# A change to a kernel

A Trainium2 kernel in Tile. Each change is traced through the code before it is run; then its result is given, and at the end why.

## The inputs

From the reference program:

~~~python
D_MODEL = 1024
BATCH = 1
SEQ = 256
DEPTH = 2
N_CONV_LAYERS = DEPTH // 2
N_MLA_LAYERS = DEPTH - N_CONV_LAYERS
CONV_WIDTH = 3
V_HEAD_DIM = 128
N_HEADS = D_MODEL // V_HEAD_DIM
QK_NOPE_DIM = 128
QK_ROPE_DIM = 64
KV_LORA_RANK = D_MODEL // 4
Q_LORA_RANK = 3 * D_MODEL // 8
D_FF = -(-8 * D_MODEL // (3 * 256)) * 256
ROPE_THETA = 10000.0
RMS_EPS = 1e-6
Q_BLOCK = 128
DEPTH_2 = 1
CHUNK = 64
LEFT_CHUNKS = 8
A_HEADS = 8
A_HEAD_DIM = 64
A_WIDTH = A_HEADS * A_HEAD_DIM
REL_CLIP = 128
B_HEADS = 4
B_HEAD_DIM = 128
B_WIDTH = B_HEADS * B_HEAD_DIM
CONV_K = 4
PEER_HEADS = 8
N_KEYS = 128
N_EXPERTS = N_KEYS * N_KEYS
PEER_TOPK = 16
D_KEY = 256
PEER_BLOCK = 128
EPS = 1e-6
IN_SIZES = [A_WIDTH, A_WIDTH, A_WIDTH, 2 * B_WIDTH, B_WIDTH, B_WIDTH, B_HEADS, B_HEADS, D_MODEL, D_MODEL]
IN_COLS = sum(IN_SIZES)
_drawn_inputs = setup_inputs
def setup_inputs(seed=0):
    out = dict(first_inputs(seed))
    for name, value in second_inputs(seed + 1).items():
        if name != "x":
            out[name + "_2"] = value
    return out
def setup_inputs(seed=0):
    import zlib
    import numpy as np
    out = dict(_drawn_inputs(seed))
    spreads = {}
    factors = {'conv_ffn_norm_g': 5.12,
     'kv_norm_g': 8.0,
     'kv_latent_norm_g': 8.0,
     'mla_norm_g': 8.0,
     'mla_q_norm_g': 8.0,
     'mla_ffn_norm_g': 5.635,
     'b_ada_2': 3.042,
     'norm1_g_2': 8.0,
     'conv_b_2': 200.0,
     'b_igate_2': 64.0,
     'rel_bias_2': 8.0,
     'mlstm_norm_g_2': 29.341,
     'norm2_g_2': 21.28,
     'final_g_2': 21.281}
    for name, (base, spread) in spreads.items():
        noise = np.random.default_rng([zlib.crc32(name.encode()), seed]).standard_normal(out[name].shape)
        drawn = base * np.exp(spread * noise) if base else spread * noise
        out[name] = __import__('jax').numpy.asarray(drawn.astype(out[name].dtype))
    for name, factor in factors.items():
        out[name] = (out[name] * factor).astype(out[name].dtype)
    return out
~~~

## The kernel

This version passes the check below. Parts that the changes do not touch are left out, as marked.

~~~python
import math
from contextlib import ExitStack, contextmanager
import numpy as np
import concourse.bass as bass
import concourse.tile as tile
from concourse import mybir
from concourse._compat import with_exitstack
F32 = mybir.dt.float32
F32R = mybir.dt.float32r
BF = mybir.dt.bfloat16
I32 = mybir.dt.int32
U32 = mybir.dt.uint32
# ... lines 13 to 16 left out
P = 128
TC = dict(schedule_with_timeline_sim=True)
D = 1024
KD = D // P
T = 256
NT = T // P
# ... lines 23 to 25 left out
ROPE_HALF = 32
NOPE, PE_DIM, VD, HEADS = 128, 64, 128, 8
# ... lines 28 to 30 left out
CH = 2048
HC = 1024
LAG = 5
C_ID, C_TRI, C_TRIU, C_IOTA, C_FREQ, C_PHASE = 0, 128, 256, 384, 512, 576
# ... lines 35 to 45 left out
def bcast_rows(ap, n, offset=0):
    return bass.AP(tensor=ap.tensor, offset=ap.offset + offset, ap=[[0, P], [1, n]])
@with_exitstack
def tile_kernel(ctx, tc, A, out, taps=None):
# ... lines 50 to 52 left out
    persist = ctx.enter_context(tc.tile_pool(name="persist", bufs=1))
    small = ctx.enter_context(tc.tile_pool(name="small", bufs=4))
    xpool = ctx.enter_context(tc.tile_pool(name="xpool", bufs=1))
    strm = ctx.enter_context(tc.tile_pool(name="strm", bufs=3))
# ... lines 57 to 62 left out
    def mmps(side=None):
        if side is None:
            turn[0] += 1
            side = turn[0] % turn[1] == 0
        if side:
            return psum.tile([P, 512], F32, name="mb", tag="mb", bufs=2)
        return psum.tile([P, 512], F32, name="mm", tag="mm", bufs=6)
    def accps():
        return psum.tile([P, 512], F32, name="acc", tag="mm", bufs=6)
    @contextmanager
    def prio(d):
        p = tc.cur_priority
        tc.cur_priority = max(0, p + d)
        try:
            yield
        finally:
            tc.cur_priority = p
    def in_order():
        return tc.manual_schedule(engines={mybir.EngineType.PE})
    cst = persist.tile([P, C_END], F32)
    nc.sync.dma_start(cst, A["consts"])
    ident = cst[:, C_ID:C_ID + P]
    tri = cst[:, C_TRI:C_TRI + P]
    triu = cst[:, C_TRIU:C_TRIU + P]
    iota = cst[:, C_IOTA:C_IOTA + P]
    ones = persist.tile([P, P], F32)
    nc.vector.memset(ones, 1.0)
    minus_half = persist.tile([P, 8], F32)
    nc.vector.memset(minus_half, -0.5)
    def chunk_halves(src, F=CH, side=False, bufs=3):
        pool, sfx = (side, "2") if side else (strm, "")
        raw = pool.tile([P, CH], F32, name="raw" + sfx, tag="raw" + sfx, bufs=3 if side else 2)
        nc.sync.dma_start(raw[:, :F], src)
        for a in range(0, F, HC):
            n = min(HC, F - a)
            hi = pool.tile([P, HC], F32R, name="whi" + sfx, tag="whi" + sfx, bufs=bufs)
            lo = pool.tile([P, HC], F32R, name="wlo" + sfx, tag="wlo" + sfx, bufs=bufs)
            nc.scalar.activation(hi[:, :n], raw[:, a:a + n], AF.Copy)
            nc.vector.tensor_sub(lo[:, :n], raw[:, a:a + n], hi[:, :n])
            yield hi, lo
    def split(hi, lo, src):
        nc.scalar.activation(hi, src, AF.Copy)
        nc.vector.tensor_sub(lo, src, hi)
    def mm(ps, lhsT, rhs, start, stop):
        nc.tensor.matmul(ps, lhsT, rhs, start=start, stop=stop, skip_group_check=True)
    def ws3(ps, W, X, first=True, last=True, late=False):
        n = len(W)
        seq = []
        if late:
            seq += [(W[k][0], X[k][0]) for k in range(n)]
            seq += [(W[k][1], X[k][0]) for k in range(n)]
            seq += [(W[k][0], X[k][1]) for k in range(n)]
        else:
            for k in range(n):
                seq += [(W[k][0], X[k][0]), (W[k][0], X[k][1]), (W[k][1], X[k][0])]
        for i, (w, x) in enumerate(seq):
            mm(ps, w, x, first and i == 0, last and i == len(seq) - 1)
    def ts3(pss, xh, xl, wh, wl, first, last):
        J = len(pss)
        for j in range(J):
            mm(pss[j], xh, wh[j], first, False)
        for j in range(J):
# ... lines 125 to 136 stand in the diff
        nc.gpsimd.tensor_scalar(ms, ss, 1.0 / n, EPS, op0=ALU.mult, op1=ALU.add)
        r = small.tile([P, m], F32, name="rs", tag=f"rs{m}")
        nc.gpsimd.tensor_tensor(r, ms, minus_half[:, :m], op=ALU.pow)
        return r
    def rstd_of(src, n, junk):
        ss = small.tile([P, 1], F32, name="ss", tag="ss")
        nc.scalar.activation(junk[:, :n], src, AF.Square, accum_out=ss)
        return rsqrt(ss, n)
    def load_row(name, n, src=None):
        g = rows.tile([P, D], F32, name="grow", tag="grow", bufs=3)
        nc.gpsimd.dma_start(g[:, :n], src if src is not None else bcast_rows(A[name], n))
        return g[:, :n]
    def xn_tile():
        return rows.tile([P, D], F32, name="xn", tag="xn", bufs=2)
    def junk_tile():
        return rows.tile([P, D], BF, name="junk", tag="junk", bufs=2)
    def to_T(src, nk, hi, lo, tt):
        for k0 in range(0, nk, 4):
            g = min(4, nk - k0)
            ps = mmps()
            for i in range(g):
                nc.tensor.transpose(ps[:, i * P:(i + 1) * P], src[:, (k0 + i) * P:(k0 + i + 1) * P], ident)
            pv = ps[:, :g * P].rearrange("p (g t) -> p g t", g=g)
            split(hi[:, k0:k0 + g, tt * P:(tt + 1) * P], lo[:, k0:k0 + g, tt * P:(tt + 1) * P], pv)
    def xT_tiles(pool, nk, tag):
        hi = pool.tile([P, nk, T], F32R, name=tag + "h", tag=tag + "h")
        lo = pool.tile([P, nk, T], F32R, name=tag + "l", tag=tag + "l")
        return hi, lo
    def xlist(hi, lo, nk):
        return [(hi[:, k, :], lo[:, k, :]) for k in range(nk)]
# ... lines 167 to 172 stand in the diff
            s = hres[:, tt, j * 512:(j + 1) * 512]
            nc.vector.tensor_add(s, s, acc[tt][j])
    def acc4():
        turn[1] = 2
        return [[accps() for _ in range(2)] for _ in range(NT)]
    class OutProj:
        def __init__(self, name, n, pool, done, lag=3, bufs=3):
            self.name, self.n, self.pool, self.done, self.lag, self.bufs = name, n, pool, done, lag, bufs
            self.pend, self.got, self.acc = [], {}, None
        def weights(self, j):
            if j not in self.got:
                i = j // 2 * 2
                self.got[i], self.got[i + 1] = list(chunk_halves(A[self.name][i // 2], side=self.pool, bufs=self.bufs))
            return self.got[j]
        def one(self, j, yh, yl, tt):
            wh, wl = self.weights(j)
            s = slice(tt * P, (tt + 1) * P)
            ts3(self.acc[tt], yh[:, s], yl[:, s], [wh[:, :512], wh[:, 512:]], [wl[:, :512], wl[:, 512:]],
                j == 0, j == self.n - 1)
        def push(self, *item):
            self.pend.append(item)
            if len(self.pend) > self.lag:
                x = self.pend.pop(0)
                self.acc = self.acc or acc4()
                for tt in range(NT):
                    self.one(*x, tt)
        def finish(self):
            self.acc = self.acc or acc4()
            while len(self.pend) > self.lag:
                x = self.pend.pop(0)
                for tt in range(NT):
                    self.one(*x, tt)
            with in_order():
                for tt in range(NT):
                    for x in self.pend:
                        self.one(*x, tt)
            for tt in range(NT):
                self.done(self.acc, tt)
            turn[1] = 4
    def norm_T(g, hi, lo, rs=None, tiles=range(NT)):
        for tt in tiles:
            r = rs[tt] if rs else rstd_of(hres[:, tt, :], D, junk_tile())
            xn = xn_tile()
            for j in range(2):
                o = slice(j * 512, (j + 1) * 512)
                nc.vector.scalar_tensor_tensor(xn[:, o], hres[:, tt, o], r, g[:, o], op0=ALU.mult, op1=ALU.mult)
            to_T(xn, KD, hi, lo, tt)
    MOD = dram.tile([6, D], F32, name="mods")
    CS = []
    def ffn(wk, gname, w13, w2, extra=None):
        g = load_row(gname, D)
        hi, lo = xT_tiles(xpool, KD, "pT")
        X = xlist(hi, lo, KD)
        NF = D_FF // P
        proj = OutProj(w2, NF, wk, residual, lag=LAG, bufs=LAG + 1)
        Ws = [list(chunk_halves(A[w13][0])), list(chunk_halves(A[w13][1], side=wk, bufs=LAG + 1))]
        h2h = wk.tile([P, 2, T], F32R, name="h2h")
        h2l = wk.tile([P, 2, T], F32R, name="h2l")
        for tt in range(NT):
            s = slice(tt * P, (tt + 1) * P)
            with prio(-200 * (1 - tt)):
                norm_T(g, hi, lo, tiles=[tt])
            ps = mmps()
            for f in range(2):
                tile_first(ps[:, f * T:(f + 1) * T], hi, lo, s, Ws[f], T)
            pv = ps.rearrange("p (f c t) -> p f c t", f=2, c=2)
            sg = wk.tile([P, 2, P], F32, name="sg", tag="sg", bufs=2)
            nc.scalar.activation(sg, pv[:, :, 0], AF.Silu)
            hr = wk.tile([P, 2, P], F32, name="hr", tag="hr", bufs=2)
            nc.vector.tensor_mul(hr, pv[:, :, 1], sg)
            pt = mmps()
            for f in range(2):
                nc.tensor.transpose(pt[:, f * P:(f + 1) * P], hr[:, f, :], ident)
            split(h2h[:, :, s], h2l[:, :, s], pt[:, :T].rearrange("p (f t) -> p f t", f=2))
        for f in range(2):
            proj.push(f, h2h[:, f, :], h2l[:, f, :])
        for f in range(2, NF):
            ps = mmps()
            W = list(chunk_halves(A[w13][f]))
# ... lines 252 to 264 left out
            split(hh, hl, hr)
            proj.push(f, hh, hl)
            if extra:
                extra(f)
        proj.finish()
    def conv_mixer(wk):
        g = load_row("conv_norm_g", D)
        cw = wk.tile([P, KD, 3], F32)
        nc.gpsimd.dma_start(cw, A["conv_w"])
        hi, lo = xT_tiles(xpool, KD, "pT")
        norm_T(g, hi, lo)
        X = xlist(hi, lo, KD)
        halves = iter(h for c in range(12) for h in chunk_halves(A["conv_w_in"][c]))
        proj = OutProj("conv_w_out", KD, wk, residual, lag=LAG, bufs=LAG + 1)
        for j in range(KD):
            pa = mmps()
            pb = mmps()
            for c, o in ((1, pa[:, :T]), (2, pa[:, T:]), (0, pb[:, :T])):
                hw, lw = next(halves)
# ... lines 284 to 286 left out
            nc.scalar.activation(gc, pa[:, :T], AF.Copy)
# ... lines 288 to 298 left out
            split(yh, yl, y)
            proj.push(j, yh, yl)
        proj.finish()
    def ada(wk):
        c = wk.tile([P, KD], F32, name="cc", tag="cc")
        nc.gpsimd.dma_start(c, A["c_2"])
# ... lines 305 to 307 left out
        def step(i):
# ... lines 309 to 312 left out
            raw = wk.tile([P, CH], F32, name="raw2", tag="raw2", bufs=3)
            nc.sync.dma_start(raw, A["w_ada_2"][i])
            for h in range(2):
                k = 2 * q + h
                s = raw[:, h * HC:(h + 1) * HC]
# ... lines 318 to 322 left out
                return
            b = wk.tile([1, D], F32, name="badaj", tag="badaj", bufs=1)
            nc.gpsimd.dma_start(b, A["b_ada_2"][None, m * D:(m + 1) * D])
            r = wk.tile([1, D], F32, name="modr", tag="modr", bufs=1)
            for j in range(2):
                ps = mmps(True)
                mm(ps, ones, ac[:, j * 512:(j + 1) * 512], True, True)
                nc.vector.tensor_add(r[:, j * 512:(j + 1) * 512], ps[0:1, :], b[:, j * 512:(j + 1) * 512])
            if m in (1, 4):
                gn = wk.tile([1, D], F32, name="gmod", tag="gmod", bufs=1)
                nc.gpsimd.dma_start(gn, A["norm1_g_2" if m == 1 else "norm2_g_2"][None, :])
                nc.vector.scalar_tensor_tensor(r, r, 1.0, gn, op0=ALU.add, op1=ALU.mult)
            nc.gpsimd.dma_start(MOD[m:m + 1, :], r)
        return step
# ... lines 337 to 343 stand in the diff
        nc.vector.tensor_copy(pf, pos)
        for tt in range(NT):
            ang = wk.tile([P, ROPE_HALF], F32, name="ang", tag="ang", bufs=2)
            nc.vector.tensor_scalar(ang, cst[:, C_FREQ:C_FREQ + ROPE_HALF], pf[:, tt:tt + 1], None, op0=ALU.mult)
            n = wk.tile([P, ROPE_HALF], F32, name="rn", tag="rn", bufs=2)
            magic = 12582912.0
            nc.vector.tensor_scalar(n, ang, 1.0 / (2.0 * math.pi), magic, op0=ALU.mult, op1=ALU.add)
            nc.vector.tensor_scalar(n, n, magic, None, op0=ALU.subtract)
            c1 = 6.28125
            c2 = float(np.float32(2.0 * math.pi - c1))
            c2 = float((np.array([c2], np.float32).view(np.uint32) & np.uint32(0xFFFFF000)).view(np.float32)[0])
            c3 = 2.0 * math.pi - c1 - c2
            for cc in (c1, c2, c3):
                nc.vector.scalar_tensor_tensor(ang, n, -cc, ang, op0=ALU.mult, op1=ALU.add)
            nc.vector.tensor_scalar(ang, ang, math.pi, -math.pi, op0=ALU.min, op1=ALU.max)
            nc.scalar.activation(cs[:, tt, 1, :], ang, AF.Sin)
            ab = wk.tile([P, ROPE_HALF], F32, name="rab", tag="rab", bufs=2)
            nc.vector.scalar_tensor_tensor(ab, ang, -1.0, ang, op0=ALU.mult, op1=ALU.max)
            nc.vector.tensor_scalar(ab, ab, -1.0, math.pi / 2, op0=ALU.mult, op1=ALU.add)
            nc.scalar.activation(cs[:, tt, 0, :], ab, AF.Sin)
        return cs
    def apply_rope(wk, dst, src, cs, tt, nh):
        cos = cs[:, tt, 0:1, :].to_broadcast([P, nh, ROPE_HALF])
        sin = cs[:, tt, 1:2, :].to_broadcast([P, nh, ROPE_HALF])
        a = wk.tile([P, nh, ROPE_HALF], F32, name="rpa", tag="rpa", bufs=2)
        b = wk.tile([P, nh, ROPE_HALF], F32, name="rpb", tag="rpb", bufs=2)
        x1, x2 = src[:, :, :ROPE_HALF], src[:, :, ROPE_HALF:]
        nc.vector.tensor_mul(a, x1, cos)
        nc.vector.tensor_mul(b, x2, sin)
        nc.vector.tensor_sub(dst[:, :, :ROPE_HALF], a, b)
        a2 = wk.tile([P, nh, ROPE_HALF], F32, name="rpa", tag="rpa", bufs=2)
        b2 = wk.tile([P, nh, ROPE_HALF], F32, name="rpb", tag="rpb", bufs=2)
        nc.vector.tensor_mul(a2, x1, sin)
        nc.vector.tensor_mul(b2, x2, cos)
        nc.vector.tensor_add(dst[:, :, ROPE_HALF:], a2, b2)
    def softmax4(wk, src0, src1, scale):
# ... lines 380 to 395 left out
        nc.vector.tensor_tensor(p0, p0, rc[:, :4, None].to_broadcast([P, 4, P]), op=ALU.mult)
        nc.vector.tensor_tensor(p1, p1, rc[:, 4:, None].to_broadcast([P, 4, T]), op=ALU.mult)
        return p0, p1
    def probsT(wk, p0, p1):
        t = [mmps() for _ in range(3)]
        for h in range(4):
            o = slice(h * P, (h + 1) * P)
            nc.tensor.transpose(t[0][:, o], p0[:, h, :], ident)
            nc.tensor.transpose(t[1][:, o], p1[:, h, :P], ident)
            nc.tensor.transpose(t[2][:, o], p1[:, h, P:], ident)
        pT0 = wk.tile([P, 4, T], F32, name="pT0", tag="pT0", bufs=2)
        pT1 = wk.tile([P, 4, P], F32, name="pT1", tag="pT1", bufs=2)
        v = [x.rearrange("p (h t) -> p h t", h=4) for x in t]
        nc.scalar.activation(pT0[:, :, :P], v[0], AF.Copy)
        nc.vector.tensor_copy(pT0[:, :, P:], v[1])
        nc.scalar.activation(pT1, v[2], AF.Copy)
# ... lines 412 to 472 stand in the diff
            ps = mmps()
            for i in range(2):
# ... lines 475 to 494 stand in the diff
            for q in range(2):
                wh = strm.tile([P, HC], F32R, name="whi", tag="whi")
                wl = strm.tile([P, HC], F32R, name="wlo", tag="wlo")
                split(wh[:, :768], wl[:, :768], raw[:, q * 768:(q + 1) * 768])
                ps = mmps()
                for i in range(2):
                    ws3(ps[:, i * T:(i + 1) * T],
                        [(wh[:, k * 256 + i * P:k * 256 + (i + 1) * P], wl[:, k * 256 + i * P:k * 256 + (i + 1) * P])
# ... lines 503 to 530 stand in the diff
            for i in range(4):
                h = 4 * g + i
# ... lines 533 to 545 stand in the diff
            res = []
            for c in range(2):
                po = mmps()
                for i in range(2):
                    h = 4 * g + 2 * c + i
                    mm(po[:, i * T:(i + 1) * T], vt[:, 0, h * P:(h + 1) * P], pT0[:, 2 * c + i, :], True, False)
                    mm(po[:, i * T + P:(i + 1) * T], vt[:, 1, h * P:(h + 1) * P], pT1[:, 2 * c + i, :], False, True)
                oh = wk.tile([P, 2, T], F32R, name="hh", tag="hh", bufs=4)
                ol = wk.tile([P, 2, T], F32R, name="hl", tag="hl", bufs=4)
                split(oh, ol, po.rearrange("p (a t) -> p a t", a=2))
                res += [(4 * g + 2 * c + i, oh[:, i, :], ol[:, i, :]) for i in range(2)]
            return res
        s0 = scores(0)
# ... lines 559 to 567 stand in the diff
        xn = xn_tile()
        for j in range(2):
            o = slice(j * 512, (j + 1) * 512)
            nc.vector.scalar_tensor_tensor(xn[:, o], hres[:, tt, o], r, Gm[:, o], op0=ALU.mult, op1=ALU.mult)
            nc.vector.tensor_add(xn[:, o], xn[:, o], Sm[:, o])
        to_T(xn, KD, hi, lo, tt)
    def block2(wk):
        fg = load_row("final_norm_g", D)
        G1, S1 = mod_row(1), mod_row(0)
        hi, lo = xT_tiles(xpool, KD, "pT")
        for tt in range(NT):
            r = rstd_of(hres[:, tt, :], D, junk_tile())
            nc.vector.scalar_tensor_tensor(hres[:, tt, :], hres[:, tt, :], r, fg, op0=ALU.mult, op1=ALU.mult)
            r2 = rstd_of(hres[:, tt, :], D, junk_tile())
            modulate_T(hi, lo, tt, r2, G1, S1)
        X = xlist(hi, lo, KD)
        tap("x1", hres)
        def ws_cols(wname, ntile, evac):
            for c in range(ntile // 2):
                hs = list(chunk_halves(A[wname][c]))
                ps = mmps()
# ... lines 589 to 593 left out
        def ts_cols(wname, evac):
            pss = [mmps() for _ in range(NT)]
            k = 0
            for c in range(2):
                for hw, lw in chunk_halves(A[wname][c]):
                    for i in range(2):
                        o = slice(i * 512, (i + 1) * 512)
                        for tt in range(NT):
                            s = slice(tt * P, (tt + 1) * P)
                            ts3([pss[tt]], hi[:, k, s], lo[:, k, s], [hw[:, o]], [lw[:, o]], k == 0, k == KD - 1)
                        k += 1
            for tt in range(NT):
                evac(tt, pss[tt])
        wif = wk.tile([P, KD * 8], F32, name="wif")
        nc.gpsimd.dma_start(wif, A["w_if"])
        wifh = wk.tile([P, KD * 8], F32R, name="wifh")
        wifl = wk.tile([P, KD * 8], F32R, name="wifl")
        split(wifh, wifl, wif)
        bif = wk.tile([P, 8], F32, name="bif")
        nc.gpsimd.dma_start(bif, bcast_rows(A["b_if"], 8))
        cw = wk.tile([P, KD, 4], F32, name="cw2")
        nc.gpsimd.dma_start(cw, A["conv_w_2"])
        cb = wk.tile([P, KD], F32, name="cb2")
        nc.gpsimd.dma_start(cb, A["conv_b_2"])
        relb = wk.tile([P, A_HEADS, 2, P], F32, name="relb")
        nc.gpsimd.dma_start(relb, A["rel_bias_2"])
# ... lines 620 to 622 left out
        for tt in range(NT):
            s = slice(tt * P, (tt + 1) * P)
            ps = mmps()
            for k in range(KD):
                o = slice(k * 8, (k + 1) * 8)
                ts3([ps[:, :8]], hi[:, k, s], lo[:, k, s], [wifh[:, o]], [wifl[:, o]], k == 0, k == KD - 1)
# ... lines 629 to 638 left out
        ps = mmps()
        mm(ps[:, 0:4], triu, LF[:, 0, :], True, True)
        mm(ps[:, 4:8], ones, LF[:, 0, :], True, False)
        mm(ps[:, 4:8], triu, LF[:, 1, :], False, True)
# ... lines 643 to 647 left out
        pw = [mmps() for _ in range(NT)]
        for tt in range(NT):
            for h in range(4):
                nc.tensor.transpose(pw[tt][:, h * P:(h + 1) * P], Wc[:, tt, h:h + 1].to_broadcast([P, P]), ident)
        trib = tri[:, None, :].to_broadcast([P, 4, P])
        pv = [p.rearrange("p (h t) -> p h t", h=4) for p in pw]
        nc.vector.tensor_add(WD0, pv[0], trib)
        nc.scalar.activation(WD1[:, :, :P], pv[0], AF.Copy)
        nc.vector.tensor_add(WD1[:, :, P:], pv[1], trib)
        Ms = wk.tile([P, NT, 4], F32, name="Ms")
        DN = wk.tile([P, NT, 4], F32, name="DN")
        for tt, wd in ((0, WD0), (1, WD1)):
            nc.vector.tensor_reduce(Ms[:, tt, :], wd, axis=AX.X, op=ALU.max)
        nc.vector.tensor_scalar(Ms, Ms, 0.0, -1.0, op0=ALU.max, op1=ALU.mult)
        for tt, wd in ((0, WD0), (1, WD1)):
# ... lines 663 to 667 left out
        def evac_qkb(c, ps):
            z = wk.tile([P, 2, T + 4], F32, name="zq", tag="zq", bufs=2)
            nc.gpsimd.memset(z[:, :, 1:4], 0.0)
            nc.scalar.activation(z[:, :, 4:], ps, AF.Copy)
# ... lines 672 to 683 left out
        ts_cols("w_vb", lambda tt, ps: nc.scalar.activation(vb[:, tt, :], ps, AF.Copy))
# ... lines 685 to 688 left out
        pq = [mmps() for _ in range(3)]
        for h in range(4):
            mm(pq[0][:, h * P:(h + 1) * P], qkT[:, h, :P], qkT[:, 4 + h, :P], True, True)
        for h in range(4):
            mm(pq[1 + h // 2][:, (h % 2) * T:(h % 2 + 1) * T], qkT[:, h, P:], qkT[:, 4 + h, :], True, True)
# ... lines 694 to 705 left out
        for tt in range(NT):
            po = mmps()
            for h in range(4):
                o = slice(h * P, (h + 1) * P)
                mm(po[:, o], mT0[:, h, tt * P:(tt + 1) * P], vb[:, 0, o], True, not tt)
                if tt:
                    mm(po[:, o], mT1[:, h, :], vb[:, 1, o], False, True)
            nc.vector.tensor_tensor(HB[:, tt, :].rearrange("p (h d) -> p h d", h=4), po.rearrange("p (h d) -> p h d", h=4),
                                    dd[:, tt, :, None].to_broadcast([P, 4, P]), op=ALU.mult)
            for h in range(4):
                nc.scalar.activation(junk_tile()[:, :P], HB[:, tt, h * P:(h + 1) * P], AF.Square, accum_out=ss[:, tt, h:h + 1])
        r = rsqrt(ss.rearrange("p t h -> p (t h)"), B_DIM)
        for tt in range(NT):
            hv = HB[:, tt, :].rearrange("p (h d) -> p h d", h=4)
            nc.vector.tensor_tensor(hv, hv, r[:, tt * 4:tt * 4 + 4, None].to_broadcast([P, 4, P]), op=ALU.mult)
# ... lines 721 to 725 left out
        def evac_qa(c, ps):
            for i in range(2):
                o = slice(i * 64, (i + 1) * 64)
                nc.scalar.activation(qaT[o, 2 * c:2 * c + 2, i, :], ps[o], AF.Copy)
        kaT = wk.tile([P, 4, T], F32, name="kaT")
        ws_cols("w_qa", 4, evac_qa)
        ws_cols("w_ka", 4, lambda c, ps: nc.scalar.activation(kaT[:, 2 * c:2 * c + 2, :], ps, AF.Copy))
        va = wk.tile([P, NT, 512], F32, name="va")
        ts_cols("w_va", lambda tt, ps: nc.scalar.activation(va[:, tt, :], ps, AF.Copy))
        yah, yal = xT_tiles(wk, 4, "yaT")
        for g in range(2):
            sp = [mmps() for _ in range(3)]
            for i in range(4):
                h = 4 * g + i
                mm(sp[0][:, i * P:(i + 1) * P], qaT[:, h // 2, h % 2, :P], kaT[:, h // 2, :P], True, True)
            for i in range(4):
                h = 4 * g + i
                mm(sp[1 + i // 2][:, (i % 2) * T:(i % 2 + 1) * T], qaT[:, h // 2, h % 2, P:], kaT[:, h // 2, :], True, True)
# ... lines 744 to 753 left out
            po = mmps()
            for i in range(4):
# ... lines 756 to 758 left out
                mm(po[b:b + 64, o:o + T], va[:, 0, h * 64:(h + 1) * 64], pT0[:, i, :], True, False)
                mm(po[b:b + 64, o + P:o + T], va[:, 1, h * 64:(h + 1) * 64], pT1[:, i, :], False, True)
            split(yah[:, 2 * g:2 * g + 2, :], yal[:, 2 * g:2 * g + 2, :], po.rearrange("p (a t) -> p a t", a=2))
# ... lines 762 to 765 left out
        for tt in range(NT):
            nc.vector.scalar_tensor_tensor(HB[:, tt, :], sob[:, tt, :], 1.0, HB[:, tt, :], op0=ALU.add, op1=ALU.mult)
            nc.vector.tensor_scalar(HB[:, tt, :], HB[:, tt, :], 0.5, None, op0=ALU.mult)
            to_T(HB[:, tt, :], 4, ybh, ybl, tt)
# ... lines 770 to 775 left out
        def gated(acc, tt):
            for j in range(2):
                o = slice(j * 512, (j + 1) * 512)
                t = wk.tile([P, 512], F32, name="rt", tag="cvq", bufs=2)
                nc.vector.tensor_mul(t, acc[tt][j], GT1[:, o])
                nc.vector.tensor_add(hres[:, tt, o], hres[:, tt, o], t)
        proj = OutProj("w_out_2", KD, False, gated, lag=2)
        halves = iter(h for c in range(4) for h in chunk_halves(A["w_br"][c]))
        for j in range(KD):
            ps = mmps()
            hw, lw = next(halves)
# ... lines 787 to 797 left out
            nc.scalar.activation(yh, a, AF.Copy, scale=0.5)
            nc.vector.scalar_tensor_tensor(yl, a, 0.5, yh.bitcast(F32), op0=ALU.mult, op1=ALU.subtract)
            proj.push(j, yh, yl)
        proj.finish()
    with tc.tile_pool(name="wk1", bufs=1, reuse_waits="tile") as wk:
        conv_mixer(wk)
        tap("h1", hres)
# ... lines 805 to 812 left out
        tap("h2", hres)
    with tc.tile_pool(name="wk2", bufs=1, reuse_waits="tile") as wk:
        mla(wk)
        tap("h3", hres)
    with tc.tile_pool(name="wk3", bufs=1, reuse_waits="tile") as wk:
        ffn(wk, "mla_ffn_norm_g", "mla_ffn_w13", "mla_ffn_w2")
        tap("h4", hres)
    with tc.tile_pool(name="wk4", bufs=1, reuse_waits="tile") as wk:
        block2(wk)
        tap("x2", hres)
    hTh, hTl = xT_tiles(xpool, KD, "pT")
    G2, S2 = mod_row(4), mod_row(3)
    for tt in range(NT):
        r = rstd_of(hres[:, tt, :], D, junk_tile())
        modulate_T(hTh, hTl, tt, r, G2, S2)
    xs = dram.tile([P, NT, D], F32, name="xs")
    nc.gpsimd.dma_start(xs, hres)
# ... lines 830 to 840 left out
    g3 = pk.tile([P, 3, T], BF, name="g3")
    S = [take(2048) for _ in range(NT)]
    for c in range(8):
        hs = list(chunk_halves(A["w_peer_q"][c]))
        ps = mmps()
# ... lines 846 to 850 left out
        qh, ql = q2[:, 0, :], q2[:, 1, :]
        split(qh, ql, ps)
        kraw = pk.tile([P, 2 * P], F32, name="kraw", tag="kraw", bufs=1)
        nc.gpsimd.dma_start(kraw, A["peer_keys"][:, c * 2 * P:(c + 1) * 2 * P])
        kh = pk.tile([P, 2 * P], F32R, name="kh", tag="kh", bufs=1)
        kl = pk.tile([P, 2 * P], F32R, name="kl", tag="kl", bufs=1)
        split(kh, kl, kraw)
        pz = mmps()
        for tt in range(NT):
            for i in range(2):
                o = slice(i * P, (i + 1) * P)
                s = slice(i * T + tt * P, i * T + (tt + 1) * P)
                ts3([pz[:, (tt * 2 + i) * P:(tt * 2 + i + 1) * P]], qh[:, s], ql[:, s],
                    [kh[:, o]], [kl[:, o]], True, True)
        for tt in range(NT):
            nc.scalar.activation(S[tt][:, c * 256:(c + 1) * 256], pz[:, tt * 256:(tt + 1) * 256], AF.Copy)
    for tt in range(NT):
        tap(f"s{tt}", S[tt])
    def u_pair(c):
        hs = list(chunk_halves(A["peer_u"][c]))
        ps = mmps(False)
# ... lines 872 to 892 left out
    def topk(tt):
# ... lines 894 to 896 left out
        nc.gpsimd.tensor_tensor(cand.rearrange("p (h i j) -> p h i j", h=PH, i=16),
                                v4[:, :, 0, :, None].to_broadcast([P, PH, 16, 16]),
                                v4[:, :, 1, None, :].to_broadcast([P, PH, 16, 16]), op=ALU.add)
# ... lines 900 to 905 left out
        for q in range(2):
            e3 = cand.rearrange("p (k j) -> p k j", j=16)
            nc.vector.tensor_tensor(e3, cf[:, q * P:(q + 1) * P, None].to_broadcast([P, P, 16]),
                                    iota[:, None, :16].to_broadcast([P, P, 16]), op=ALU.is_equal)
            e4 = cand.rearrange("p (h k j) -> p h k j", h=PH, k=16)
            nc.gpsimd.tensor_tensor(e4, e4, i4[:, :, q, None, :].to_broadcast([P, PH, 16, 16]), op=ALU.mult)
            nc.vector.tensor_reduce(iw[:, q * P:(q + 1) * P], e3, axis=AX.X, op=ALU.add)
        tap(f"iw{tt}", iw)
        with prio(-LOW):
            ps = mmps(True)
            for q in range(2):
                nc.tensor.transpose(ps[:, q * P:(q + 1) * P], iw[:, q * P:(q + 1) * P], ident)
            nc.scalar.activation(iT[:, :, tt * P:(tt + 1) * P], ps[:, :2 * P].rearrange("p (q t) -> p q t", q=2), AF.Copy)
    def gates():
# ... lines 920 to 922 left out
        nc.vector.tensor_tensor(e3, b3, b3[:, :, 0:1].to_broadcast([P, 16, 16]), op=ALU.subtract)
        with prio(-LOW):
# ... lines 925 to 927 left out
        nc.vector.tensor_tensor(b3, e3, gsum[:, :, None].to_broadcast([P, 16, 16]), op=ALU.mult)
        for tt in range(NT):
            tap(f"gate{tt}", BV[:, tt * P:(tt + 1) * P])
        with prio(-LOW):
            ps = mmps(True)
            for tt in range(NT):
                nc.tensor.transpose(ps[:, tt * P:(tt + 1) * P], BV[:, tt * P:(tt + 1) * P], ident)
            nc.scalar.activation(gT, ps[:, :T], AF.Copy)
# ... lines 936 to 940 left out
    with prio(LOW):
# ... lines 942 to 946 left out
    def weights8(half, t0):
        ps = mmps(True)
        n = 8
        one = pk.tile([P, n * 384], BF, name="one", tag="one", bufs=2)
# ... lines 951 to 954 left out
        ts = slice(t0, t0 + n)
        nc.vector.tensor_tensor(B, iota[:, None, :].to_broadcast([P, n, P]), iT[:, 1, ts, None].to_broadcast([P, n, P]), op=ALU.is_equal)
        nc.vector.tensor_tensor(E, io[:, None, :].to_broadcast([P, n, 64]), iT[:, 0, ts, None].to_broadcast([P, n, 64]), op=ALU.is_equal)
        for i in range(3):
            nc.gpsimd.tensor_tensor(Aw[:, i], E, g3[:, i, ts, None].to_broadcast([P, n, 64]), op=ALU.mult)
        with prio(-2 * LOW):
            for t in range(n):
                o = ps[:, t * 64:(t + 1) * 64]
                for i in range(3):
                    mm(o, B[:, t, :], Aw[:, i, t, :], i == 0, i == 2)
        v = ST[half][:, :, t0:t0 + n].rearrange("p i t -> p t i")
        nc.vector.tensor_tensor(v, ps.rearrange("p (t i) -> p t i", t=n), v, op=ALU.mult)
    def v_split(c):
# ... lines 968 to 970 left out
        split(ah, al, ST[half][:, o:o + 2, :])
        return ah, al, list(chunk_halves(A["peer_v"][c]))
    def v_half(x, i, tt, first=False, last=False):
        ah, al, hs = x
        wh, wl = hs[i]
        s = slice(tt * P, (tt + 1) * P)
        ts3(acc[tt], ah[:, i, s], al[:, i, s], [wh[:, :512], wh[:, 512:]], [wl[:, :512], wl[:, 512:]], first, last)
    with prio(LOW):
# ... lines 979 to 982 left out
    with prio(LOW):
# ... lines 984 to 998 left out
    nc.gpsimd.dma_start(ge[:, 1, :], bcast_rows(A["final_g_2"], D))
# ... lines 1000 to 1005 left out
    with in_order():
        for tt in range(NT):
            for i in range(2):
                v_half(x, i, tt, last=i == 1)
    for tt in range(NT):
# ... lines 1011 to 1065 left out
    at = np.cumsum([0, 512, 512, 512, 1024, 512, 512, 4, 4, 1024, 1024])
# ... lines 1067 to 1088 left out
def kernel(**inputs):
# ... lines 1090 to 1093 left out
    A = {n: nc.dram_tensor("in_" + n, v.shape, mybir.dt.from_np(v.dtype), kind="ExternalInput").ap()
# ... lines 1095 to 1100 left out
~~~

## The check

Each version is built for the chip and then run in the instruction-level simulator with its race detector on. The run must end, and the outputs must be finite and agree with the reference within bounds. A version can fail by a data race, a semaphore race, a deadlock, NaN or inf, wrong values, a read of memory that it has not written, or a refusal by the build. The simulator fills memory that was never written with NaN and refuses most reads of bytes that still belong to an earlier tile. Tile gives a tile its slot at its first write; tiles of one tag take their slots in the order in which the code first writes them, while other ready work may be reordered; a deadlock over slots is found when the kernel is built.

## Change 1, to the kernel above

~~~diff
--- before.py
+++ after.py
@@ -125,12 +125,15 @@
             mm(pss[j], xh, wl[j], False, False)
         for j in range(J):
             mm(pss[j], xl, wh[j], False, last)
-    def tile_first(o, xh, xl, s, halves, n):
-        for a, (wh, wl) in enumerate(halves):
-            ks = [(a * KD // 2 + i, slice(i * n, (i + 1) * n)) for i in range(KD // 2)]
-            for x, w in ((xh, wh), (xh, wl), (xl, wh)):
-                for k, c in ks:
-                    mm(o, x[:, k, s], w[:, c], k == 0 and w is wh and x is xh, k == KD - 1 and x is xl)
+    def ts_parts(o, parts, first=True, last=True):
+        for a, part in enumerate(parts):
+            for q in range(3):
+                for i, (xh, xl, wh, wl) in enumerate(part):
+                    mm(o, xl if q == 2 else xh, wl if q == 1 else wh, first and a + q + i == 0,
+                       last and a == len(parts) - 1 and q == 2 and i == len(part) - 1)
+    def tile_first(o, xh, xl, s, halves, n, per=KD // 2, first=True, last=True, k0=0):
+        ts_parts(o, [[(xh[:, k0 + a * per + i, s], xl[:, k0 + a * per + i, s], wh[:, i * n:(i + 1) * n], wl[:, i * n:(i + 1) * n])
+                      for i in range(per)] for a, (wh, wl) in enumerate(halves)], first, last)
     def rsqrt(ss, n):
         m = ss.shape[1]
         ms = small.tile([P, m], F32, name="ms", tag=f"ms{m}")
@@ -167,6 +170,10 @@
     rows_pool = tc.tile_pool(name="rows", bufs=1)
     rows = rows_pool.__enter__()
     hres = rows.tile([P, NT, D], F32, name="hres")
+    identb = rows.tile([P, P], BF)
+    nc.vector.tensor_copy(identb, ident)
+    trib = rows.tile([P, P], BF)
+    nc.vector.tensor_copy(trib, tri)
     nc.sync.dma_start(hres, A["x"])
     def residual(acc, tt):
         for j in range(2):
@@ -337,7 +344,7 @@
     def mod_row(m):
         return load_row(None, D, bcast_rows(MOD, D, m * D))
     def rope_tables(wk):
-        cs = persist.tile([P, NT, 2, ROPE_HALF], F32, name="rope")
+        cs = rows.tile([P, NT, 2, ROPE_HALF], F32, name="rope")
         pos = wk.tile([P, NT], I32, name="pos")
         nc.gpsimd.dma_start(pos, A["positions"])
         pf = wk.tile([P, NT], F32, name="posf")
@@ -412,61 +419,83 @@
         return pT0, pT1
     def mla(wk):
         cs = CS[0]
+        KVL, QL = 256, 384
+        KW = KVL + PE_DIM
         gk = load_row("kv_norm_g", D)
         gq = load_row("mla_norm_g", D)
         hi, lo = xT_tiles(xpool, KD, "pT")
         hq, lq = xT_tiles(wk, KD, "xQ")
-        rs = [rstd_of(hres[:, tt, :], D, junk_tile()) for tt in range(NT)]
-        norm_T(gk, hi, lo, rs)
-        norm_T(gq, hq, lq, rs)
-        def down(wname, n, xh, xl):
-            pss = [mmps()[:, :n] for _ in range(NT)]
-            k = 0
+        dkh = wk.tile([P, KD, KW], F32R, name="dkh", tag="qnT")
+        dkl = wk.tile([P, KD, KW], F32R, name="dkl", tag="qpT")
+        for c in range(2):
+            raw = strm.tile([P, CH], F32, name="raw", tag="raw", bufs=2)
+            nc.sync.dma_start(raw[:, :4 * KW], A["w_dkv"][c])
+            for q in range(2):
+                k = 4 * c + 2 * q
+                split(dkh[:, k:k + 2, :].rearrange("p k n -> p (k n)"), dkl[:, k:k + 2, :].rearrange("p k n -> p (k n)"),
+                      raw[:, 2 * q * KW:2 * (q + 1) * KW])
+        def dq_halves():
             for c in range(2):
                 raw = strm.tile([P, CH], F32, name="raw", tag="raw", bufs=2)
-                nc.sync.dma_start(raw[:, :4 * n], A[wname][c])
+                nc.sync.dma_start(raw[:, :4 * QL], A["mla_w_dq"][c])
                 for q in range(2):
                     wh = strm.tile([P, HC], F32R, name="whi", tag="whi")
                     wl = strm.tile([P, HC], F32R, name="wlo", tag="wlo")
-                    split(wh[:, :2 * n], wl[:, :2 * n], raw[:, 2 * q * n:2 * (q + 1) * n])
-                    for i in range(2):
-                        o = slice(i * n, (i + 1) * n)
-                        for tt in range(NT):
-                            s = slice(tt * P, (tt + 1) * P)
-                            ts3([pss[tt]], xh[:, k, s], xl[:, k, s], [wh[:, o]], [wl[:, o]], k == 0, k == KD - 1)
-                        k += 1
-            return pss
-        KVL = 256
-        QL = 384
+                    split(wh[:, :2 * QL], wl[:, :2 * QL], raw[:, 2 * q * QL:2 * (q + 1) * QL])
+                    yield wh, wl
+        dq = dq_halves()
+        dqw = [next(dq) for _ in range(3)]
+        ckv, cq = [None] * NT, [None] * NT
+        for tt in range(NT):
+            s = slice(tt * P, (tt + 1) * P)
+            with prio(-300 * (1 - tt)):
+                rs = {tt: rstd_of(hres[:, tt, :], D, junk_tile())}
+                norm_T(gk, hi, lo, rs, [tt])
+                norm_T(gq, hq, lq, rs, [tt])
+            ckv[tt] = mmps()[:, :KW]
+            ts_parts(ckv[tt], [[(hi[:, k, s], lo[:, k, s], dkh[:, k, :], dkl[:, k, :]) for k in range(a, a + 4)]
+                               for a in (0, 4)])
+            cq[tt] = mmps()[:, :QL]
+            tile_first(cq[tt], hq, lq, s, dqw, QL, 2, True, False)
+        dqw = [next(dq)]
+        for tt in range(NT):
+            tile_first(cq[tt], hq, lq, slice(tt * P, (tt + 1) * P), dqw, QL, 2, False, True, 6)
         gl = load_row("kv_latent_norm_g", KVL)
         ch, cl = xT_tiles(wk, 2, "cT")
         kpeT = wk.tile([P, T], F32, name="kpeT")
-        ckv = down("w_dkv", 320, hi, lo)
-        for tt in range(NT):
-            craw = wk.tile([P, 320], F32, name="craw", tag="craw", bufs=2)
-            nc.scalar.activation(craw, ckv[tt], AF.Copy)
-            r = rstd_of(craw[:, :KVL], KVL, junk_tile())
-            cn = wk.tile([P, KVL], F32, name="cn", tag="cn", bufs=2)
-            nc.vector.scalar_tensor_tensor(cn, craw[:, :KVL], r, gl, op0=ALU.mult, op1=ALU.mult)
-            to_T(cn, 2, ch, cl, tt)
+        for tt in range(NT):
+            with prio(-400):
+                r = rstd_of(ckv[tt][:, :KVL], KVL, junk_tile())
+                cn = wk.tile([P, KVL], F32, name="cn", tag="cn", bufs=2)
+                nc.vector.scalar_tensor_tensor(cn, ckv[tt][:, :KVL], r, gl, op0=ALU.mult, op1=ALU.mult)
+                craw = wk.tile([P, 1, PE_DIM], F32, name="craw", tag="craw", bufs=2)
+                nc.scalar.activation(craw[:, 0, :], ckv[tt][:, KVL:], AF.Copy)
+                to_T(cn, 2, ch, cl, tt)
             kp = wk.tile([P, 2, 64], F32, name="kp", tag="kp", bufs=2)
-            apply_rope(wk, kp[:, 0:1, :], craw[:, KVL:].rearrange("p (o d) -> p o d", o=1), cs, tt, 1)
+            apply_rope(wk, kp[:, 0:1, :], craw, cs, tt, 1)
             nc.gpsimd.tensor_copy(kp[:, 1, :], kp[:, 0, :])
             ps = mmps()
             nc.tensor.transpose(ps[:, :P], kp.rearrange("p a d -> p (a d)"), ident)
             nc.scalar.activation(kpeT[:, tt * P:(tt + 1) * P], ps[:, :P], AF.Copy)
         gqn = load_row("mla_q_norm_g", QL)
         qh, ql = xT_tiles(wk, 3, "qT")
-        cq = down("mla_w_dq", QL, hq, lq)
-        for tt in range(NT):
-            craw = wk.tile([P, QL], F32, name="qraw", tag="qraw", bufs=2)
-            nc.scalar.activation(craw, cq[tt], AF.Copy)
-            r = rstd_of(craw, QL, junk_tile())
-            cn = wk.tile([P, QL], F32, name="qn", tag="qn", bufs=2)
-            nc.vector.scalar_tensor_tensor(cn, craw, r, gqn, op0=ALU.mult, op1=ALU.mult)
-            to_T(cn, 3, qh, ql, tt)
+        for tt in range(NT):
+            with prio(-400):
+                r = rstd_of(cq[tt], QL, junk_tile())
+                cn = wk.tile([P, QL], F32, name="qn", tag="qn", bufs=2)
+                nc.vector.scalar_tensor_tensor(cn, cq[tt], r, gqn, op0=ALU.mult, op1=ALU.mult)
+                to_T(cn, 3, qh, ql, tt)
         kT = wk.tile([P, HEADS, T], F32, name="kT", tag="xQh")
         vt = wk.tile([P, NT, D], F32, name="vt", tag="xQl")
+        wv = list(chunk_halves(A["w_ukv"][1]))
+        for tt in range(NT):
+            pss = [mmps() for _ in range(2)]
+            s = slice(tt * P, (tt + 1) * P)
+            for k in range(2):
+                ts3(pss, ch[:, k, s], cl[:, k, s], [wv[k][0][:, :512], wv[k][0][:, 512:]],
+                    [wv[k][1][:, :512], wv[k][1][:, 512:]], k == 0, k == 1)
+            for j in range(2):
+                nc.scalar.activation(vt[:, tt, j * 512:(j + 1) * 512], pss[j], AF.Copy)
         wk_h = list(chunk_halves(A["w_ukv"][0]))
         CX = xlist(ch, cl, 2)
         for h in range(0, HEADS, 2):
@@ -475,20 +504,30 @@
                 o = (h + i) * P
                 ws3(ps[:, i * T:(i + 1) * T], [(wk_h[k][0][:, o:o + P], wk_h[k][1][:, o:o + P]) for k in range(2)], CX)
             nc.scalar.activation(kT[:, h:h + 2, :], ps.rearrange("p (a t) -> p a t", a=2), AF.Copy)
-        wv = list(chunk_halves(A["w_ukv"][1]))
-        for tt in range(NT):
-            pss = [mmps() for _ in range(2)]
-            s = slice(tt * P, (tt + 1) * P)
-            for k in range(2):
-                ts3(pss, ch[:, k, s], cl[:, k, s], [wv[k][0][:, :512], wv[k][0][:, 512:]],
-                    [wv[k][1][:, :512], wv[k][1][:, 512:]], k == 0, k == 1)
-            for j in range(2):
-                nc.scalar.activation(vt[:, tt, j * 512:(j + 1) * 512], pss[j], AF.Copy)
-        qnT = wk.tile([P, HEADS, T], F32, name="qnT")
-        qpT = wk.tile([P, HEADS // 2, 2, T], F32, name="qpT")
+        qnT = wk.tile([P, HEADS, T], F32, name="qnT", tag="qnT")
+        qpT = wk.tile([P, HEADS // 2, 2, T], F32, name="qpT", tag="qpT")
         nc.gpsimd.memset(qpT[0:64, :, 1, :], 0.0)
         nc.gpsimd.memset(qpT[64:128, :, 0, :], 0.0)
         QX = xlist(qh, ql, 3)
+        pss = [mmps() for _ in range(NT)]
+        for a, (wh, wl) in enumerate(chunk_halves(A["mla_w_uq"][2], 1536)):
+            for tt in range(NT):
+                s = slice(tt * P, (tt + 1) * P)
+                for k in range(2 - a):
+                    o = slice(k * 512, (k + 1) * 512)
+                    ts3([pss[tt]], qh[:, 2 * a + k, s], ql[:, 2 * a + k, s], [wh[:, o]], [wl[:, o]], a + k == 0, a == 1)
+        for tt in range(NT):
+            qp = wk.tile([P, HEADS, 64], F32, name="qp", tag="qp", bufs=2)
+            nc.scalar.activation(qp.rearrange("p h d -> p (h d)"), pss[tt], AF.Copy)
+            qr = wk.tile([P, HEADS, 64], F32, name="qr", tag="qr", bufs=2)
+            apply_rope(wk, qr, qp, cs, tt, HEADS)
+            ps = mmps()
+            for i in range(4):
+                nc.tensor.transpose(ps[:, i * P:(i + 1) * P], qr[:, 2 * i:2 * i + 2, :].rearrange("p a d -> p (a d)"), ident)
+            pv = ps.rearrange("p (g t) -> p g t", g=4)
+            for i in range(2):
+                o = slice(i * 64, (i + 1) * 64)
+                nc.scalar.activation(qpT[o, :, i, tt * P:(tt + 1) * P], pv[o], AF.Copy)
         for c in range(2):
             raw = strm.tile([P, CH], F32, name="raw", tag="raw", bufs=2)
             nc.sync.dma_start(raw[:, :1536], A["mla_w_uq"][c])
@@ -503,28 +542,6 @@
                          for k in range(3)], QX)
                 h = c * 4 + q * 2
                 nc.scalar.activation(qnT[:, h:h + 2, :], ps.rearrange("p (a t) -> p a t", a=2), AF.Copy)
-        raw = strm.tile([P, CH], F32, name="raw", tag="raw", bufs=2)
-        nc.sync.dma_start(raw[:, :1536], A["mla_w_uq"][2])
-        pss = [mmps() for _ in range(NT)]
-        for k in range(3):
-            wh = strm.tile([P, HC], F32R, name="whi", tag="whi")
-            wl = strm.tile([P, HC], F32R, name="wlo", tag="wlo")
-            split(wh[:, :512], wl[:, :512], raw[:, k * 512:(k + 1) * 512])
-            for tt in range(NT):
-                s = slice(tt * P, (tt + 1) * P)
-                ts3([pss[tt]], qh[:, k, s], ql[:, k, s], [wh[:, :512]], [wl[:, :512]], k == 0, k == 2)
-        for tt in range(NT):
-            qp = wk.tile([P, HEADS, 64], F32, name="qp", tag="qp", bufs=2)
-            nc.scalar.activation(qp.rearrange("p h d -> p (h d)"), pss[tt], AF.Copy)
-            qr = wk.tile([P, HEADS, 64], F32, name="qr", tag="qr", bufs=2)
-            apply_rope(wk, qr, qp, cs, tt, HEADS)
-            ps = mmps()
-            for i in range(4):
-                nc.tensor.transpose(ps[:, i * P:(i + 1) * P], qr[:, 2 * i:2 * i + 2, :].rearrange("p a d -> p (a d)"), ident)
-            pv = ps.rearrange("p (g t) -> p g t", g=4)
-            for i in range(2):
-                o = slice(i * 64, (i + 1) * 64)
-                nc.scalar.activation(qpT[o, :, i, tt * P:(tt + 1) * P], pv[o], AF.Copy)
         scale = (NOPE + PE_DIM) ** -0.5
         def scores(g):
             out = [mmps() for _ in range(3)]
@@ -533,13 +550,13 @@
                 o = out[0][:, i * P:(i + 1) * P]
                 mm(o, qnT[:, h, :P], kT[:, h, :P], True, False)
                 mm(o, qpT[:, h // 2, h % 2, :P], kpeT[:, :P], False, False)
-                mm(o, ident, tri, False, True)
+                mm(o, identb, trib, False, True)
             for i in range(4):
                 h = 4 * g + i
                 o = out[1 + i // 2][:, (i % 2) * T:(i % 2 + 1) * T]
                 mm(o, qnT[:, h, P:], kT[:, h, :], True, False)
                 mm(o, qpT[:, h // 2, h % 2, P:], kpeT, False, False)
-                mm(o[:, P:], ident, tri, False, True)
+                mm(o[:, P:], identb, trib, False, True)
             return [out[0].rearrange("p (h t) -> p h t", h=4)] + [x.rearrange("p (h t) -> p h t", h=2) for x in out[1:]]
         def values(g, p0, p1):
             pT0, pT1 = probsT(wk, p0, p1)
@@ -559,9 +576,20 @@
         s1 = scores(1)
         p = softmax4(wk, s0[0], s0[1:], scale)
         q = softmax4(wk, s1[0], s1[1:], scale)
-        proj = OutProj("mla_w_o", KD, False, residual)
+        proj = OutProj("mla_w_o", KD, False, residual, lag=4)
+        wq = [wk.tile([P, 2, HC], F32R, name="woq", tag=t) for t in ("qnT", "qpT")]
+        def last_two():
+            raw = strm.tile([P, CH], F32, name="raw", tag="raw", bufs=2)
+            nc.sync.dma_start(raw, A["mla_w_o"][3])
+            for i in range(2):
+                split(wq[0][:, i, :], wq[1][:, i, :], raw[:, i * HC:(i + 1) * HC])
+                proj.got[6 + i] = (wq[0][:, i, :], wq[1][:, i, :])
         for g, x in ((0, p), (1, q)):
             for y in values(g, *x):
+                if y[0] == 6:
+                    for j in (0, 2, 4):
+                        proj.weights(j)
+                    last_two()
                 proj.push(*y)
         proj.finish()
     def modulate_T(hi, lo, tt, r, Gm, Sm):
~~~

### Trace

1. Hunks in order.
 - `tile_first` is rebuilt on `ts_parts`, with new arguments `per`, `first`, `last`, `k0`; it writes PSUM accumulation groups.
 - `identb` and `trib`, [128,128] BF, are added to `rows`.
 - `rope` moves from `persist` to `rows`.
 - The front of `mla`: `dkh`/`dkl` [128,8,320] F32R on tags `qnT`/`qpT`; `dq_halves` on `whi`/`wlo`; `down` is removed; `ckv`/`cq` are read straight from PSUM; `vt` is computed before `kT`.
 - The rope part of `mla_w_uq[2]` moves ahead and uses `chunk_halves`.
 - The mask matmuls take `identb, trib`.
 - `OutProj` gets `lag=4`, with the last weight chunk in `wq` on tags `qnT`/`qpT`.

2. Does the new `tile_first` do the same sums in `ffn`? The call is `tile_first(ps[:, f * T:(f + 1) * T], hi, lo, s, Ws[f], T)`, so per=4 and k0=0. Part 0 holds k=0..3 and part 1 holds k=4..7, with columns `i*256:(i+1)*256` up to 1024. Start fires at a=q=i=0 only. Stop fires at a=1, q=2, i=3. The products are xh·wh, xh·wl, xl·wh. The f=1 start clears the written-bits of the bank, but group f=0 is complete and its data stay, as the Trainium skill's PSUM page states: bits are cleared, not data.

3. Who writes `identb` and `trib` before use? `tensor_copy` from `ident` and `tri`, slices of `cst`, which its DMA filled. `block2` assigns a local `trib` in its own function, so `scores` in `mla` sees the outer tile. A bf16 matmul adds into the fp32 group; both operands are bf16, as in `weights8`. Identity entries are exact. Rounding a large negative mask moves it by under one percent, and zeros stay zero. The constant's value is in lines left out; only a value next to the fp32 maximum would round to infinity.

4. `rope` in `rows`: `cs` is read by `apply_rope` inside `mla`. `rows` is still open in `block2`, whose `load_row` and `xn_tile` use it, so the tile outlives its readers.

5. Space in `mla`. Tags `qnT` and `qpT` go from 8192 to 10240 bytes, +4096 together. `craw` goes from 2×1280 to 2×256, −2048. `qraw` goes, −3072. `rows` +1024 and `persist` −512. The net is −512 bytes. The other phases with `rows` open gain 512 bytes; their total cannot be formed from the printed lines.

6. The `dkv` weights. c=0: k=0 takes raw 0:640 and k=2 takes 640:1280. c=1: k=4 and k=6. That is the order the removed `down` counted. All eight planes of `dkh` and `dkl` are written before a matmul. `ts_parts(ckv[tt], ...)` has parts 0..3 and 4..7: start at k=0, stop at k=7, q=2, 320 columns in one bank. Matching shapes: lhsT [128,128], rhs [128,320].

7. The `dq` weights and slots. `whi` has 3 slots. `dqw` takes all three (k=0..5); both tt trips read them through `tile_first(..., dqw, QL, 2, True, False)`, columns to 768. The fourth `next(dq)` needs a slot. Can it be freed? Half 0's readers are the tt=0 and tt=1 matmuls, earlier in the code, and they need `hq`, `lq` and PSUM, never the fourth half. So it frees. The second call has k0=6 and first=False, and stops at q=2, i=1. Each `cq[tt]` owns a bank, so no other start clears its bits while the group stays open.

8. PSUM count. Each tt trip takes four transpose tiles, then `ckv`, then `cq`: positions 5, 6, 11, 12 are long-lived. `turn[1]` is 4 after `finish`, so one position in four goes to `mb`; no two of 5, 6, 11, 12 differ by a multiple of 4, so at most one sits in `mb` (2 slots) and at most four in `mm` (6 slots). Transposes always find a slot. `prio(-400)` only brings ready work forward; the readers of `ckv` and `cq` need no later tile.

9. Direct PSUM reads. `rstd_of(ckv[tt][:, :KVL], ...)` is ScalarE with one PSUM source. `scalar_tensor_tensor(cn, ckv..., r, gl, ...)` has one PSUM tensor, the other in SBUF, which is legal. Then the `craw` copy on ScalarE may run beside VectorE's read of the same bank. Is that a collision? Tile serializes any two engines on one bank within a tensor, so it closes. `craw` [128,1,64] gets all 64 columns from 256:320 and suits `apply_rope` with nh=1.

10. `norm_T(gk, hi, lo, rs, [tt])`: `rs` is a dict holding key tt, so `rs[tt]` exists. `gqn` is the fourth `grow` on three slots and waits for `gk`, last read in the tt=1 norm. `vt` on `xQl` and `kT` on `xQh` wait for all `cq` matmuls, which do not depend on them. `wv` and `wk_h` take four `whi`: the fourth waits on `wv[0]`, whose matmuls are already written above.

11. The rope chunk: `chunk_halves(..., 1536)` gives 1024 then 512 columns. a=0: k=0,1; a=1: k=0, reading plane 2. Start at a+k=0 only, stop at a=1. No column past 512 of the second half is read. `qpT` first waits for `dkl`'s readers, the `ckv` matmuls; its zero halves and rope halves together cover all 128 partitions before `scores`.

12. The projection with lag 4. `values(0)` pushes 0..3, no pop. `values(1)` issues all its PSUM work before pushes 4..7. Push 4 pops 0 and calls `acc4`; push 5 pops 1. At y=6, `weights(2)` and `weights(4)` run: halves 2, 3, 4, 5. Slots: half 3 waits on one(0), half 4 on one(1), half 5 on one(2). The last is written later in the code, in push 6. Is that a cycle? one(2) needs half 2, its y tile and `acc`; none needs half 5, and the `last_two` splits do not either. ScalarE can take them while half 5's split waits, since Tile reorders ready work and generates releases from all accessors. `last_two`'s `raw` takes chunk 1's slot, freed by half 3.

13. `wq` is first written in `last_two`, after `scores(1)` has issued every read of `qnT` and `qpT`; the tile release orders it. `got[6]`, `got[7]` are set, so `weights(6)` returns them without loading. `finish` holds 4..7: halves 4 and 5 in slots, 6 and 7 in `wq`, no slot wanted inside `in_order`. The four `hh`/`hl` pairs have bufs=4, exactly the tiles still live.

14. Weighing. No printed line leads to a fault. The riskiest access is half 5's slot, freed only by a one(2) written later; step 12 closes it, since `self.one(*x, tt)` for x=2 needs nothing behind it. The `wq` reuse of `qnT`/`qpT` closes with the last `scores` reads. Residual doubts are the unseen mask constant and 512 more bytes in other phases. The forecast is that the version passes.

Verdict before the run: it passes the check (chance of passing: 84 in 100).

### Result

The version passed the check.

## Why change 1 passed

A near version deadlocked:

~~~text
DeadlockException: Deadlock detected!
Tile grow_6095 (needed by I-6096, InstDMACopy from kernel.py::150) is waiting for a slot of tag 'grow' (without tag= or offset=, a tile's tag is its name) of pool 'rows' (bufs=3); all of that tag's slots are held by grow_4172, grow_6091, grow_6093.
Tile whi_4085 (needed by I-4087, InstActivation from kernel.py::100) is waiting for a slot of tag 'whi' (without tag= or offset=, a tile's tag is its name) of pool 'strm' (bufs=3); all of that tag's slots are held by whi_4071, whi_4075, whi_4081.
If the tiles on a line above must be live at the same time, raise bufs= for their tag or give some of them another tag.
[cut]
~~~

From that version to this one:

~~~diff
--- before.py
+++ after.py
@@ -551,6 +551,5 @@
                 mm(o, qnT[:, h, :P], kT[:, h, :P], True, False)
                 mm(o, qpT[:, h // 2, h % 2, :P], kpeT[:, :P], False, False)
-            v = [out[0].rearrange("p (h t) -> p h t", h=4)] + [x.rearrange("p (h t) -> p h t", h=2) for x in out[1:]]
-            mm(v[0], identb, trib[:, None, :].to_broadcast([P, 4, P]), False, True)
+                mm(o, identb, trib, False, True)
             for i in range(4):
                 h = 4 * g + i
@@ -558,7 +557,6 @@
                 mm(o, qnT[:, h, P:], kT[:, h, :], True, False)
                 mm(o, qpT[:, h // 2, h % 2, P:], kpeT, False, False)
-                if i % 2:
-                    mm(v[1 + i // 2][:, :, P:], identb, trib[:, None, :].to_broadcast([P, 2, P]), False, True)
-            return v
+                mm(o[:, P:], identb, trib, False, True)
+            return [out[0].rearrange("p (h t) -> p h t", h=4)] + [x.rearrange("p (h t) -> p h t", h=2) for x in out[1:]]
         def values(g, p0, p1):
             pT0, pT1 = probsT(wk, p0, p1)
@@ -592,5 +590,5 @@
                     for j in (0, 2, 4):
                         proj.weights(j)
-                    proj.weights(6)
+                    last_two()
                 proj.push(*y)
         proj.finish()
~~~

The place that could break is `proj.finish()`. With `lag=4`, pushes 4 to 7 pop 0 to 3, so `self.pend` holds 4, 5, 6 and 7. Under `in_order()` PE runs 4, 5, 6, 7 for tt=0 and only then for tt=1, so all four weight halves must be live together, while `whi` has three slots in `strm`.

`last_two()` keeps this right. It splits chunk 3 into `wq`, on the wk tags `qnT` and `qpT`, and sets `proj.got[6 + i]`, leaving only halves 4 and 5 in `whi` during `finish`. `scores(1)` stands before it in the code, so the last reads of those tags are already written.

The near version has `proj.weights(6)` there; its mask matmuls differ too, but they take no new tile. Half 7 then needs a fourth slot. Half 4's slot frees only after its tt=1 matmuls, which stand behind tt=0's matmul on half 7. The message fits: `whi_4085` waits while `whi_4071`, `whi_4075` and `whi_4081` hold the tag, likely halves 7, 4, 5 and 6. The `grow_6095` wait is likely a consequence: rows loads behind the stalled projection. The deciding rule is that a slot frees only after its tile's last reader; the code's order and the message's slot list agree with it.

On a chip. No chip run of this version is shown, and a pass in the simulator leaves that open.

The trace in hindsight. The forecast was right. Step 13 decided it: "halves 4 and 5 in slots, 6 and 7 in `wq`, no slot wanted inside `in_order`". Step 14 nevertheless ranked half 5's slot as the riskiest access, ahead of this one.

Step 13 is false in "exactly the tiles still live": in `finish` the pending heads 4 to 7 sit in two `hh`/`hl` pairs; four are live only from `values(1)` writing its second pair until `one(1)` has read the first pair.

Recounted and holding: step 5's −512 bytes, step 8's positions 5, 6, 11, 12, and step 12's slot waits.

Step 3 rested on the left-out mask constant, and step 5 on totals that are not printed; the pass settles both for the simulator. Step 12's remark on ScalarE taking ready work was partly a guess about scheduling.

To carry over. When a deferred-work lag is raised and the tail runs in fixed order over several row tiles, count the weight tiles live across the whole tail against the tag's slots, and check that any borrowed tag's last reader precedes the new write.
